# A change to a kernel

A Trainium2 kernel in raw Bass. Each change is traced through the code before it is run; then its result is given, and at the end why.

## The inputs

From the reference program:

~~~python
D_MODEL = 1024
BATCH = 1
SEQ = 256
DEPTH = 1
DEC_BATCH = 1
DEC_SEQ = 64
PAST_LEN = 512
CHUNK = 64
N_META = 16
N_HEADS = 8
N_KV = 2
Q_PER_KV = N_HEADS // N_KV
HEAD_DIM = 64
D_ATTN = N_HEADS * HEAD_DIM
D_KV = N_KV * HEAD_DIM
WINDOW = 128
WIN_CHUNKS = WINDOW // CHUNK
ROPE_DIM = HEAD_DIM // 4
ROPE_THETA = 500000.0
D_RNN = D_MODEL
N_RNN_BLOCKS = 8
RNN_BLOCK = D_RNN // N_RNN_BLOCKS
CONV_W = 4
LRU_C = 8.0
N_GROUPS = 4
EXPERTS_PER_GROUP = 4
N_EXPERTS = N_GROUPS * EXPERTS_PER_GROUP
TOP_K_INNER = 2
D_EXPERT = 512
ALPHA = (2 * DEPTH) ** 0.25
BETA = (8 * DEPTH) ** -0.25
LN_EPS = 1e-5
D_IN = D_ATTN + 2 * D_KV + 2 * D_RNN + 2 * D_MODEL
IN_SPLITS = (D_ATTN, D_ATTN + D_KV, D_ATTN + 2 * D_KV, D_ATTN + 2 * D_KV + D_RNN, D_ATTN + 2 * D_KV + 2 * D_RNN)
kernel_name = 'hybrid_swa_sink_rglru_hmoe_stream_step'
~~~

The reference program's inputs, by name, type and shape:

~~~text
x_prompt: float32 [1, 256, 1024]
x_sample: float32 [1, 64, 1024]
cache_meta_k: float32 [1, 1, 16, 2, 64]
cache_meta_v: float32 [1, 1, 16, 2, 64]
cache_win_k: float32 [1, 1, 128, 2, 64]
cache_win_v: float32 [1, 1, 128, 2, 64]
state_conv: float32 [1, 1, 3, 1024]
state_h: float32 [1, 1, 1024]
meta_tokens: float32 [16, 1024]
ln_in_g: float32 [1024]
ln_in_b: float32 [1024]
w_in: float32 [1, 1024, 4864]
b_gate: float32 [1, 2048]
attn_sinks: float32 [1, 8]
conv_w: float32 [1, 4, 1024]
conv_b: float32 [1, 1024]
w_rg_a: float32 [1, 8, 128, 128]
b_rg_a: float32 [1, 1024]
w_rg_x: float32 [1, 8, 128, 128]
b_rg_x: float32 [1, 1024]
lru_lambda: float32 [1, 1024]
w_branch_attn: float32 [1, 512, 1024]
w_branch_rnn: float32 [1, 1024, 1024]
w_out: float32 [1, 1024, 1024]
ln1_g: float32 [1, 1024]
ln1_b: float32 [1, 1024]
w_group: float32 [1, 1024, 4]
b_group: float32 [1, 4]
w_router: float32 [1, 1024, 4, 4]
b_router: float32 [1, 4, 4]
w_gate: float32 [1, 16, 1024, 512]
w_up: float32 [1, 16, 1024, 512]
w_down: float32 [1, 16, 512, 1024]
ln2_g: float32 [1, 1024]
ln2_b: float32 [1, 1024]
~~~

## The kernel

This version passes the check below. Parts that the changes do not touch are left out, as marked.

~~~python
from contextlib import ExitStack
import numpy as np
import concourse.bass as bass
from concourse import mybir
F32 = mybir.dt.float32
I32 = mybir.dt.int32
ALU = mybir.AluOpType
ACT = mybir.ActivationFunctionType
AX_X = mybir.AxisListType.X
P = 128
D = 1024
KD = D // P
SEQ, DEC, META = 256, 64, 16
NTOK = SEQ + DEC
# ... lines 15 to 18 left out
ROT = HD // 4
HALF = ROT // 2
# ... lines 21 to 23 left out
CONVW = 4
# ... lines 25 to 28 left out
NE = NG * EPG
# ... lines 30 to 32 left out
OUT_ROWS = (128, 128, DEC)
TP = META + SEQ
GAP = CONVW - 1
TW = TP + GAP + DEC
# ... lines 37 to 45 left out
RING = 6
# ... lines 47 to 51 left out
def const_layout():
    cols, at = {}, 0
# ... lines 54 to 95 left out
class Ring:
# ... lines 97 to 105 left out
    def claim(self, eng, name):
        _, free, n = self.sems(name)
# ... lines 108 to 110 left out
    def arrived(self, eng, name):
        full, _, n = self.sems(name)
        eng.wait_ge(full, n + 1)
        return self.bank(name)
    def emptied(self, eng, name):
        _, free, n = self.sems(name)
        eng.wait_ge(free, n + 1)
    def f_full(self, name):
        return self.sems(name)[0]
    def f_free(self, name):
        return self.sems(name)[1]
class Steps:
    def __init__(self, eng, sem):
        self.eng, self.sem, self.n = eng, sem, 0
# ... lines 125 to 128 left out
    def settle(self):
        self.eng.wait_ge(self.sem, self.n)
# ... lines 131 to 133 left out
CHUNKS = 5
# ... lines 135 to 138 left out
def chunk_blocks(c):
    if c == 4:
        return [(0, P), (P, DEC + META)]
    lo, hi, off = chunk_keys(c)
    out, at, end = [], 0, off + hi - lo
    while at < end:
        out.append((at, min(P, end - at)))
        at += P
    return out + [(end, META)]
def pe_fills():
# ... lines 149 to 157 left out
    gr = iter(range(KD))
    for c in range(CHUNKS + 1):
        if c < CHUNKS:
# ... lines 161 to 163 left out
        for _ in range(GR_AFTER[c]):
            m.append(("gr", next(gr)))
    for mm in range(KD):
        m += [("ga", mm), ("gr_gate", mm), ("pa", mm), ("pr", mm)]
    s.append("tail")
    for kind, j in OUT_ORDER:
        s += [(kind, j, h) for h in range(2)]
# ... lines 171 to 177 stand in the diff
        def sb(name, shape, dt=F32):
            return ctx.enter_context(nc.sbuf_tensor(name, shape, dt))
        def sem(name):
            return ctx.enter_context(nc.semaphore(name))
        EXP = KD * FE + KD * FE + KF * D
        slots = sb("expert_slots", [P, 3 * EXP])
        NWORK = 3 * D + KD * (NALL + META) + 2 * KD * NTOK + 4 * NTOK + 160
# ... lines 185 to 190 left out
        class Area:
            def __init__(self, tensor, base, end):
                self.t, self.at, self.end = tensor, base, end
            def take(self, *dims):
                n = int(np.prod(dims))
                ap = self.t[:, self.at:self.at + n]
                self.at += n
                assert self.at <= self.end, (self.at, self.end)
                if len(dims) == 2:
                    ap = ap.rearrange("p (a b) -> p a b", b=dims[1])
                if len(dims) == 3:
                    ap = ap.rearrange("p (a b c) -> p a b c", b=dims[1], c=dims[2])
                return ap
        def cst(name):
            return const[:, CC[name][0]:CC[name][1]]
        ident, before, ones = cst("ident"), cst("before"), cst("ones")
        scr = Area(slots, 0, 2 * EXP)
        qkv = scr.take(3, QKV)
        qT = scr.take(CHUNKS, 4 * CHUNK)
        kT = scr.take(NALL)
        kTs = scr.take(WIN + DEC + META)
        vM, vS, vW = scr.take(P), scr.take(P), scr.take(P)
        kW, kS = scr.take(P), scr.take(P)
        prob = [scr.take(4, 272), scr.take(4, 272)]
        pT = scr.take(3, 512)
        xpad = scr.take(KD, XPAD)
        xc = scr.take(KD, TW)
# ... lines 218 to 226 stand in the diff
                for i in range(3)]
        w_down = [slots[:, i * EXP + 2 * KD * FE:(i + 1) * EXP].rearrange("p (k f) -> p k f", f=D)
                  for i in range(3)]
        area = Area(work, 0, NWORK)
        rows = area.take(3, D)
        zT = area.take(KD, NALL + META)
        rnnT = area.take(KD, NTOK)
        attnT = area.take(4, NTOK)
        merged = area.take(KD, NTOK)
        z1T = rnnT
        ea = Area(work, 3 * D, NWORK)
        xg = [ea.take(D) for _ in range(3)]
        xT = [ea.take(KD, CAP) for _ in range(3)]
        yo = [ea.take(512) for _ in range(3)]
        th_a, hid_a, hT_a = ea.take(256), ea.take(256), ea.take(256)
        th_b, hid_b, hT_b, yo_b = ea.take(P), ea.take(P), ea.take(P), ea.take(256)
        gb = sb("norm_rows", [P, 2, D])
        mtmp = [[gb[:, i, NTOK * w:NTOK * w + NTOK] for w in range(2)] for i in range(2)]
        fin = Area(slots, 0, 3 * EXP)
        yg = [[fin.take(D) for _ in range(2)] for _ in range(3)]
# ... lines 247 to 253 left out
        mv = sm.take(3, 2)
        rstd = sm.take(3)
# ... lines 256 to 258 left out
        sp_t = [sm.take(KD) for _ in range(6)]
        mx, m_c, nm, es, rs, dn, rd = [sm.take(2, 4) for _ in range(7)]
# ... lines 261 to 267 left out
        weight = [sm.take(3) for _ in range(2)]
        exi, exo = rt.take(15), rt.take(15)
        g_top, tie_top, slot_f = rt.take(3), rt.take(3), rt.take(3)
        top, item_of, rank_of = ([rt.take(3) for _ in range(2)] for _ in range(3))
        g_hot, e_sel = rt.take(3, 4), rt.take(3, 4)
        hot = [rt.take(3, 4) for _ in range(2)]
        cross = rt.take(3, 4, 4)
        e_hot = [rt.take(3, NE) for _ in range(2)]
        e_sum2, rank, level, where = (rt.take(3, NE) for _ in range(4))
        count_e, ov, ov_end, base = (rt.take(NE) for _ in range(4))
        ov_cmp, ov_exp = rt.take(NOV, NE), rt.take(NOV)
        eps = cst("eps")
        def vc(name, i, n=1):
            return vcol[:, VEC[name][0] + i:VEC[name][0] + i + n]
        banks = [ctx.enter_context(nc.psum_tensor(f"bank{i}", [P, 512], F32)) for i in range(8)]
        names_m, names_s = pe_fills()
        M = Ring(banks[0:4], [sem(f"m_full{i}") for i in range(4)], [sem(f"m_free{i}") for i in range(4)], names_m)
        S = Ring(banks[4:8], [sem(f"s_full{i}") for i in range(4)], [sem(f"s_free{i}") for i in range(4)], names_s)
        TB, HB, TH, YB, BB = banks[0:2], banks[2:5], banks[5], banks[6], banks[7]
        z1_dram = nc.dram_tensor("z1_rows", [NTOK, D], F32, kind="Internal")
# ... lines 288 to 291 left out
        norm_in = sem("norm_in")
# ... lines 293 to 299 left out
        var_ready = sem("var_ready")
        std_ready = sem("std_ready")
        rows_ready = sem("rows_ready")
        scaled = sem("scaled")
# ... lines 304 to 315 stand in the diff
        kv_out = sem("kv_out")
        tail_out = sem("tail_out")
        z1_out = sem("z1_out")
        lg_exp_in, lg_exp = sem("lg_exp_in"), sem("lg_exp")
# ... lines 320 to 330 left out
        ha_full, ha_tanh, ha_half, ha_made = [sem(f"ha_{n}") for n in ("full", "tanh", "half", "made")]
# ... lines 332 to 334 left out
        hb_full, hb_tanh, hb_half, hb_made = [sem(f"hb_{n}") for n in ("full", "tanh", "half", "made")]
        htb_full, htb_made = sem("htb_full"), sem("htb_made")
        yb_full, yb_made, yb_out = sem("yb_full"), sem("yb_made"), sem("yb_out")
        y_written = sem("y_written")
        yg_in = [sem(f"yg_in{j}") for j in range(3)]
        out_done = sem("out_done")
        def word(eng, at, most):
            return eng.value_load(ctrl_i[0:1, at:at + 1] if isinstance(at, int) else ctrl_i[0:1, bass.ds(at, 1)],
# ... lines 343 to 367 left out
        def _(sp):
# ... lines 369 to 371 left out
            sp.dma_start(rows[:, 0, :], xp[0:P, :]).then_inc(x_in[0], 16)
            sp.dma_start(const[:], t["const"]).then_inc(const_in, 16)
            sp.dma_start(rows[:, 1, :], xp[P:2 * P, :]).then_inc(x_in[1], 16)
            sp.dma_start(rows[0:DEC, 2, :], xs).then_inc(x_in[2], 16)
            sp.dma_start(rows[DEC:DEC + META, 2, :], t["meta_tokens"]).then_inc(x_in[2], 16)
            def unit(u):
                if u >= RING:
                    unit_consumed(sp, u - RING)
                dst, done = ring[u % RING], unit_in[u % RING]
                wide = dst.rearrange("p (k n) -> p k n", n=256)
                if u == U_RG:
                    half = dst.rearrange("p (w n e) -> p w n e", w=2, e=P)
                    sp.dma_start(half[:, 0], t["w_rg_a"][0].rearrange("n c e -> c n e")).then_inc(done, 16)
                    sp.dma_start(half[:, 1], t["w_rg_x"][0].rearrange("n c e -> c n e")).then_inc(done, 16)
                elif u < U_MERGE:
                    col = 256 * u if u < U_RG else C_GR + 256 * (u - U_GR)
                    sp.dma_start(wide, w_in[:, :, col:col + 256]).then_inc(done, 16)
                elif u < U_OUT:
                    mp, kind = divmod(u - U_MERGE, 4)
                    cols = slice(256 * mp, 256 * mp + 256)
                    if kind < 2:
                        col = C_GL + D * kind + 256 * mp
                        sp.dma_start(wide, w_in[:, :, col:col + 256]).then_inc(done, 16)
                    elif kind == 2:
                        for g in range(NKV):
                            src = w_pa[256 * g:256 * g + 256, cols].rearrange("(c d) n -> d c n", d=HD)
                            sp.dma_start(wide[HD * g:HD * g + HD, 0:4], src).then_inc(done, 16)
                    else:
                        sp.dma_start(wide, w_pr[:, cols].rearrange("(k p) n -> p k n", p=P)).then_inc(done, 16)
                else:
                    c = 256 * (u - U_OUT)
                    sp.dma_start(wide, w_o[:, c:c + 256].rearrange("(k p) n -> p k n", p=P)).then_inc(done, 16)
            def load_hidden(e, s):
                src = (t["w_gate"][0, e:e + 1], t["w_up"][0, e:e + 1]) if isinstance(e, int) else \
                    (t["w_gate"][0, bass.ds(e, 1)], t["w_up"][0, bass.ds(e, 1)])
                sp.dma_start(w_gate[s], src[0].rearrange("o (k p) f -> p (o k) f", p=P)).then_inc(g_in[s], 16)
                sp.dma_start(w_up[s], src[1].rearrange("o (k p) f -> p (o k) f", p=P)).then_inc(u_in[s], 16)
            def load_down(e, s):
                src = t["w_down"][0, e:e + 1] if isinstance(e, int) else t["w_down"][0, bass.ds(e, 1)]
                sp.dma_start(w_down[s], src.rearrange("o (k p) f -> p (o k) f", p=P)).then_inc(d_in[s], 16)
            def expert(e, s):
                load_hidden(e, s)
# ... lines 414 to 420 stand in the diff
            expert(0, 0)
            for u in range(U_MERGE + 8, U_MERGE + 12):
                unit(u)
            expert(1, 1)
            for u in range(U_MERGE + 12, NUNIT):
                unit(u)
            for u in range(NUNIT - RING, NUNIT):
                unit_consumed(sp, u)
            expert(2, 2)
            with sp.Fori(1, NE // 3) as n:
                for s in range(3):
                    i = 3 * n + s
                    sp.wait_ge(hta_full, i - 2)
                    load_hidden(i, s)
                    sp.wait_ge(ya_full, i - 2)
                    load_down(i, s)
            sp.wait_ge(hta_full, NE - 3)
            load_hidden(NE - 1, 0)
            sp.wait_ge(ya_full, NE - 3)
            load_down(NE - 1, 0)
            sp.wait_ge(ctrl_done, 1)
            count = sp.value_load(ctrl_i[0:1, W_COUNT:W_COUNT + 1], min_val=0, max_val=NOV)
            with sp.If(count > 0):
                with sp.Fori(0, count) as v:
                    sp.wait_ge(ya_full, v + NE)
                    e = sp.value_load(ctrl_i[0:1, bass.ds(v, 1)], min_val=0, max_val=NE - 1)
                    expert(e, 1)
            for j, dst in enumerate((y_prompt[0, 0:P, :], y_prompt[0, P:SEQ, :], y_sample[0])):
                sp.wait_ge(rows_ready, 7 + j)
                sp.dma_start(dst, rows[0:OUT_ROWS[j], j, :]).then_inc(out_done, 16)
            sp.wait_ge(out_done, 48)
            sp.wait_ge(kv_out, 96)
            sp.wait_ge(tail_out, 64)
        @block.gpsimd
        def _(pool):
# ... lines 456 to 464 left out
            pool.dma_start(vrow[a:b, :], t["state_h"][0, 0].rearrange("(c p) -> c p", p=P)).then_inc(vec_in, 16)
# ... lines 466 to 471 left out
            pool.dma_start(kS[DEC:DEC + META, :], t["cache_meta_k"][0, 0].rearrange(flat)).then_inc(cache_in, 16)
            pool.dma_start(vS[DEC:DEC + META, :], t["cache_meta_v"][0, 0].rearrange(flat)).then_inc(cache_in, 16)
# ... lines 474 to 484 left out
            for j in range(3):
                n = TILE_ROWS[j]
                nc.gpsimd.tensor_scalar(rows[0:n, j, :], rows[0:n, j, :], ALPHA, None, ALU.mult).then_inc(scaled, 1)
            M.emptied(pool, ("qkv", 2, 2))
            pool.dma_start(vM[0:META, :], qkv[DEC:DEC + META, 2, QKV - P:QKV]).then_inc(vm_in, 16)
# ... lines 490 to 510 left out
            for j in range(3):
                n = OUT_ROWS[j]
                nc.gpsimd.tensor_scalar(rows[0:n, j, :], rows[0:n, j, :], ALPHA, None, ALU.mult).then_inc(rows_scaled2, 1)
# ... lines 514 to 529 left out
            for j in range(3):
                for k in range(2):
                    nc.gpsimd.indirect_dma_start(
                        out=yg[j][k][0:OUT_ROWS[j], :], out_offset=None, in_=y_dram[:, :],
                        in_offset=bass.IndirectOffsetOnAxis(ap=slot_i[0:OUT_ROWS[j], k, j:j + 1], axis=0))\
                        .then_inc(yg_in[j], 16)
        @block.tensor
        def _(pe):
# ... lines 538 to 545 left out
            for j in range(3):
                n = TILE_ROWS[j]
                pe.wait_ge(rows_ready, j + 1)
# ... lines 549 to 564 left out
            nc.tensor.transpose(b[:, 0:NVEC], vrow[0:NVEC, :], ident[0:NVEC, 0:NVEC]).then_inc(S.f_full("vec"), 1)
# ... lines 566 to 602 left out
            def scores(c):
                for g in range(4):
# ... lines 605 to 608 left out
                    if c < 4:
                        lo, hi, _ = chunk_keys(c)
# ... lines 611 to 615 left out
            def attend(c):
# ... lines 617 to 624 left out
                for i in range(len(blocks)):
                    M.emptied(pe, ("PT", c, i))
                if c == 0:
                    pe.wait_ge(vm_in, 16)
                for kv in range(NKV):
                    for half in range(2):
                        g = 2 * kv + half
                        for i, (at, n) in enumerate(blocks):
# ... lines 633 to 642 left out
            for name in (("QT", 0), ("QT", 1), ("QT", 2), "KT", "KS"):
                M.emptied(pe, name)
            gr = iter(range(KD))
            for c in range(CHUNKS + 1):
                if c < CHUNKS:
# ... lines 648 to 650 left out
                for _ in range(GR_AFTER[c]):
                    cc = next(gr)
                    chan(U_GR + cc // 2, cc, ("gr", cc), lambda k: zT[:, k, META:NALL], KD)
            for m in range(KD):
                u = U_MERGE + 4 * (m // 2)
                fills = ((0, "ga", lambda k: zT[:, k, META:NALL], KD), (1, "gr_gate", lambda k: zT[:, k, META:NALL], KD),
                         (2, "pa", lambda k: attnT[:, k, :], 4), (3, "pr", lambda k: rnnT[:, k, :], KD))
                for o, name, rhs, kk in fills:
# ... lines 659 to 665 stand in the diff
            nc.tensor.transpose(b[0:64, 0:P], stage, ident).then_inc(S.f_full("tail"), 1)
            pe.wait_ge(merge_made, KD)
            for kind, j in OUT_ORDER:
                n = OUT_ROWS[j]
                if kind == "z1T":
                    pe.wait_ge(rows_ready, 3 + j + 1)
# ... lines 672 to 685 left out
            for j in range(3):
                n = OUT_ROWS[j]
                for h in range(2):
                    S.emptied(pe, ("z1T", j, h))
# ... lines 690 to 711 left out
            def turn(i, s, n):
                pe.wait_ge(xg_in[s], 16 * (n + 1))
                wait_past(pe, xt_made, i)
                for h in range(2):
                    for k in range(4):
                        mm = nc.tensor.transpose(TB[h][:, k * CAP:k * CAP + CAP], xg[s][0:CAP, P * (4 * h + k):P * (4 * h + k) + P],
                                                 ident[0:CAP, 0:CAP])
# ... lines 719 to 724 left out
            def hidden(i, s, n):
                pe.wait_ge(xt_made, i + 1)
                pe.wait_ge(g_in[s], 16 * (n + 1))
                tiles(HB[s], slice(0, 256), lambda k: xT[s][:, k, 0:FIRST],
                      lambda k, j: w_gate[s][:, k, 256 * j:256 * j + 256], KD, FIRST)
                pe.wait_ge(u_in[s], 16 * (n + 1))
                tiles(HB[s], slice(256, 512), lambda k: xT[s][:, k, 0:FIRST],
                      lambda k, j: w_up[s][:, k, 256 * j:256 * j + 256], KD, FIRST).then_inc(ha_full, 1)
            def down(i, s, n):
                pe.wait_ge(d_in[s], 16 * (n + 1))
                pe.wait_ge(hta_made, i + 1)
                wait_past(pe, ya_made, i)
                tiles(YB, slice(0, 512), lambda k: hT_a[:, P * (k % 2) + FIRST * (k // 2):P * (k % 2) + FIRST * (k // 2) + FIRST],
                      lambda k, j: w_down[s][:, k, 512 * j:512 * j + 512], KF, FIRST).then_inc(ya_full, 1)
            def turn_hidden(i):
                pe.wait_ge(ha_made, i + 1)
                for h in range(2):
# ... lines 742 to 747 stand in the diff
                pe.wait_ge(hb_made, b + 1)
                nc.tensor.transpose(BB[:, 2 * P:3 * P], hid_b, ident).then_inc(htb_full, 1)
                pe.wait_ge(d_in[s], 16 * (n + 1))
                pe.wait_ge(htb_made, b + 1)
                tiles(BB, slice(0, 256), lambda k: hT_b[:, REST * k:REST * k + REST],
# ... lines 753 to 758 left out
            def round_of(n, first):
                for s in range(3):
                    i = 3 * n + s
                    hidden(i, s, n)
                    if not (first and s == 0):
                        down(i - 1, (s - 1) % 3, n if s else n - 1)
                    turn(i + 1, (s + 1) % 3, n + (s + 1) // 3)
                    maybe_rest(i, s, n)
                    turn_hidden(i)
            turn(0, 0, 0)
# ... lines 769 to 776 stand in the diff
            count, total = overflow_words(pe)
            with pe.If(count > 0):
                with pe.Fori(0, count) as v:
                    turn(v + NE, 1, v + NE // 3)
# ... lines 781 to 783 left out
                    down(v + NE, 1, v + NE // 3)
        @block.scalar
        def _(act):
            step = Steps(act, act_step)
            run = nc.scalar.activation
            def norm_rows_load(g, b):
                for i, name in enumerate((g, b)):
                    row = t[name] if len(t[name].shape) == 2 else t[name].rearrange("(o d) -> o d", o=1)
                    act.dma_start(gb[:, i, :], row.to_broadcast([P, D])).then_inc(norm_in, 16)
            def deviation(i, j, n):
                act.wait_ge(var_ready, 3 * i + j + 1)
                run(rstd[0:n, j:j + 1], mv[0:n, j, 1:2], ACT.Sqrt, bias=eps[0:n, :], scale=1.0).then_inc(std_ready, 1)
# ... lines 796 to 799 left out
            for j in range(3):
                n = TILE_ROWS[j]
                for h in range(2):
                    b = S.arrived(act, ("zT", j, h)).rearrange("p (k n) -> p k n", n=P)
                    if j == 2:
                        nc.scalar.copy(zT[:, 4 * h:4 * h + 4, 0:META], b[:, :, DEC:DEC + META])
                    at = META + P * j
                    nc.scalar.copy(zT[:, 4 * h:4 * h + 4, at:at + n], b[:, :, 0:n]).then_inc(S.f_free(("zT", j, h)), 1)
            for j in range(3):
                n = TILE_ROWS[j]
                for u in range(3):
# ... lines 811 to 816 left out
                    nc.scalar.copy(dst, src).then_inc(M.f_free(("qkv", j, u)), 1)
# ... lines 818 to 821 left out
            run(sp_t[1], sp_t[0], ACT.Exp, scale=-1.0).then_inc(lam_exp, 1)
            for c in range(KD):
                b = M.arrived(act, ("xr", c))
                nc.scalar.copy(xpad[:, c, GAP:GAP + TP], b[:, 0:TP])
                nc.scalar.copy(xpad[:, c, TP + 2 * GAP:XPAD], b[:, TP:NALL]).then_inc(M.f_free(("xr", c)), 1)
            for j in range(3):
                n = OUT_ROWS[j]
                b = M.arrived(act, ("QT", j)).rearrange("p (c x q) -> p x c q", c=4, q=CHUNK)
                for x in range(n // CHUNK):
                    cp = nc.scalar.copy(qT[:, 2 * j + x, :].rearrange("p (c q) -> p c q", q=CHUNK), b[:, x])
                cp.then_inc(M.f_free(("QT", j)), 1)
            b = M.arrived(act, "KT")
            nc.scalar.copy(kT, b[:, 0:NALL]).then_inc(M.f_free("KT"), 1)
            b = M.arrived(act, "KS")
            nc.scalar.copy(kTs, b[:, 0:WIN + DEC + META]).then_inc(M.f_free("KS"), 1)
            act.wait_ge(cols_ready, 1)
            for c in range(KD):
                b = M.arrived(act, ("r", c))
                step(run(th_r[:, c % 2, :], b[:, 0:TW], ACT.Tanh, bias=hba[:, c:c + 1], scale=0.5))
                act.wait_ge(act_step, step.n)
                run(dec[:, c, :], th_r[:, c % 2, :], ACT.Exp, bias=nsp4[:, c:c + 1], scale=nsp4[:, c:c + 1])\
                    .then_inc(M.f_free(("r", c)), 1)
                run(inp[:, c, :], th_r[:, c % 2, :], ACT.Tanh, bias=sp4[:, c:c + 1], scale=sp4[:, c:c + 1])
# ... lines 845 to 850 stand in the diff
                off = chunk_keys(c)[2] if c < 4 else 0
                for g in range(4):
                    b = S.arrived(act, ("S", c, g))
# ... lines 854 to 859 stand in the diff
                    exps(c)
                if c >= 1:
                    for i, (_, n) in enumerate(chunk_blocks(c - 1)):
                        b = M.arrived(act, ("PT", c - 1, i))
# ... lines 864 to 879 stand in the diff
                if m >= 2:
                    act.wait_ge(merge_made, m - 1)
                for w, name in enumerate(("ga", "gr_gate")):
                    b = M.arrived(act, (name, m))
                    run(mtmp[m % 2][w], b[:, 0:NTOK], ACT.Tanh, bias=hbg[:, KD * w + m:KD * w + m + 1], scale=0.5)\
                        .then_inc(M.f_free((name, m)), 1)
            act.wait_ge(merge_made, KD)
            norm_rows_load("ln1_g", "ln1_b")
            def turned(j):
                act.wait_ge(rows_ready, 3 + j + 1)
                n = OUT_ROWS[j]
                act.dma_start(z1_dram[P * j:P * j + n, :], rows[0:n, j, :]).then_inc(z1_out, 16)
                for h in range(2):
                    b = S.arrived(act, ("z1T", j, h)).rearrange("p (k n) -> p k n", n=P)
                    nc.scalar.copy(z1T[:, 4 * h:4 * h + 4, P * j:P * j + n], b[:, :, 0:n])\
                        .then_inc(S.f_free(("z1T", j, h)), 1)
# ... lines 896 to 903 left out
            run(exo, exi, ACT.Exp).then_inc(lg_exp, 1)
            def gate_tanh(i, s):
                act.wait_ge(ha_full, i + 1)
                run(th_a, HB[s][:, 0:256], ACT.Tanh, scale=0.5).then_inc(ha_tanh, 1)
            def rows_out(i, s, n):
                act.wait_ge(ya_full, i + 1)
                wait_past(act, y_out[s], 32 * n)
                nc.scalar.copy(yo[s], YB[:, :]).then_inc(ya_made, 1)
                act.wait_ge(ya_made, i + 1)
                for h in range(2):
                    cols = slice(512 * h, 512 * h + 512)
                    dst = y_dram[i * CAP:i * CAP + FIRST, cols] if isinstance(i, int) else \
                        y_dram[bass.ds(i * CAP, FIRST), cols]
                    act.dma_start(dst, yo[s][FIRST * h:FIRST * h + FIRST, :]).then_inc(y_out[s], 16)
            def rest(i, b):
                act.wait_ge(hb_full, b + 1)
                run(th_b, BB[:, 0:P], ACT.Tanh, scale=0.5).then_inc(hb_tanh, 1)
# ... lines 921 to 927 stand in the diff
                        y_dram[bass.ds(i * CAP + FIRST, REST), cols]
                    act.dma_start(dst, yo_b[REST * j:REST * j + REST, :]).then_inc(yb_out, 16)
            def maybe_rest(i):
                has, b = rest_words(act, i)
# ... lines 932 to 937 stand in the diff
                    gate_tanh(i, s)
                    if not (first and s == 0):
                        rows_out(i - 1, (s - 1) % 3, n if s else n - 1)
                    maybe_rest(i)
# ... lines 942 to 949 stand in the diff
            with act.If(count > 0):
                with act.Fori(0, count) as v:
                    gate_tanh(v + NE, 1)
                    rest(v + NE, total + v)
                    rows_out(v + NE, 1, v + NE // 3)
# ... lines 955 to 959 left out
            nc.scalar.copy(th_a[:, 0:1], ident[:, 0:1]).then_inc(y_written, 1)
            for j in range(3):
                deviation(2, j, OUT_ROWS[j])
        @block.vector
        def _(dve):
            step = Steps(dve, dve_step)
            V = nc.vector
            tt, stt, ts = V.tensor_tensor, V.scalar_tensor_tensor, V.tensor_scalar
            def alone(inst):
                step(inst)
                step.settle()
            def moments(j, n):
                for h in range(2):
                    step(V.bn_stats(stats[0:n, j, 6 * h:6 * h + 6], rows[0:n, j, 512 * h:512 * h + 512]))
# ... lines 974 to 987 stand in the diff
                    moments(j, TILE_ROWS[j])
                if j > 0:
                    normed(0, j - 1, TILE_ROWS[j - 1])
            b = S.arrived(dve, "vec")
            V.tensor_copy(vcol, b[:, 0:NVEC]).then_inc(S.f_free("vec"), 1)
            S.emptied(dve, "vec")
            alone(ts(sp_t[1], vc("lam", 0, KD), -1.0, None, ALU.mult))
            tt(sp_t[0], sp_t[1], vc("lam", 0, KD), ALU.max).then_inc(lam_ready, 1)
            step(ts(hba, vc("b_a", 0, KD), 0.5, None, ALU.mult))
            step(ts(hbx, vc("b_x", 0, KD), 0.5, None, ALU.mult))
            step(ts(hbg, vc("b_gate", 0, 2 * KD), 0.5, None, ALU.mult))
# ... lines 999 to 1005 stand in the diff
                    M.emptied(dve, ("qkv", j, u))
                heads = qkv[0:n, j, 0:(NH + NKV) * HD].rearrange("p (h d) -> p h d", d=HD)
                x1, x2 = heads[:, :, 0:HALF], heads[:, :, HALF:ROT]
                cos = cst("cos")[0:n, HALF * j:HALF * j + HALF].unsqueeze(1).to_broadcast([n, NH + NKV, HALF])
                sin = cst("sin")[0:n, HALF * j:HALF * j + HALF].unsqueeze(1).to_broadcast([n, NH + NKV, HALF])
                for out, a, b in ((0, x1, cos), (1, x2, sin), (2, x2, cos), (3, x1, sin)):
                    step(tt(rot[out][0:n], a, b, ALU.mult))
                step.settle()
                step(tt(x1, rot[0][0:n], rot[1][0:n], ALU.subtract))
                step.settle()
                tt(x2, rot[2][0:n], rot[3][0:n], ALU.add).then_inc(roped, 1)
                dve.wait_ge(roped, j + 1)
            dve.wait_ge(lam_exp, 1)
            alone(ts(sp_t[2], sp_t[1], 2.0, None, ALU.add))
            alone(V.reciprocal(sp_t[2], sp_t[2]))
            alone(tt(sp_t[2], sp_t[2], sp_t[1], ALU.mult))
            alone(tt(sp_t[3], sp_t[2], sp_t[2], ALU.mult))
            alone(ts(sp_t[4], sp_t[3], 1.0 / 17, None, ALU.mult))
            for k in (15, 13, 11, 9, 7, 5, 3):
                alone(stt(sp_t[4], sp_t[4], 1.0 / k, sp_t[3], ALU.add, ALU.mult))
            alone(stt(sp_t[4], sp_t[4], 1.0, sp_t[2], ALU.add, ALU.mult))
            alone(ts(sp_t[5], vc("lam", 0, KD), -1.0, 0.0, ALU.mult, ALU.max))
            alone(stt(sp_t[5], sp_t[4], 2.0, sp_t[5], ALU.mult, ALU.add))
            alone(ts(sp4, sp_t[5], 0.5 * LRU_C, None, ALU.mult))
            ts(nsp4, sp_t[5], -0.5 * LRU_C, None, ALU.mult).then_inc(cols_ready, 1)
            for c in range(0, KD, 2):
                for q in (c, c + 1):
                    M.emptied(dve, ("xr", q))
                    step(ts(xc[:, q, :], xpad[:, q, 0:TW], vc("conv_w", q), vc("conv_b", q), ALU.mult, ALU.add))
                for j in range(1, CONVW):
                    for q in (c, c + 1):
                        dve.wait_ge(dve_step, step.n if j == CONVW - 1 and q > c else step.n - 1)
                        inst = stt(xc[:, q, :], xpad[:, q, j:j + TW], vc("conv_w", KD * j + q), xc[:, q, :], ALU.mult, ALU.add)
                        if j < CONVW - 1:
                            step(inst)
                        else:
                            inst.then_inc(conv_made, 1)
            for c in range(0, KD, 2):
# ... lines 1044 to 1055 stand in the diff
                    step(V.memset(prob[1][:, :, 0:chunk_keys(3)[2]], 0.0))
                n = sum(k for _, k in chunk_blocks(c)) - (chunk_keys(c)[2] if c < 4 else 0)
                k = c % 2
                for g in range(4):
                    b = S.arrived(dve, ("S", c, g))
                    step(V.tensor_reduce(mx[:, k, g:g + 1], b[:, 0:n], AX_X, ALU.max))
                step.settle()
                alone(stt(m_c[:, k, :], mx[:, k, :], HD ** -0.5, sink, ALU.mult, ALU.max))
                alone(ts(nm[:, k, :], m_c[:, k, :], -1.0, None, ALU.mult))
                tt(m_c[:, k, :], sink, m_c[:, k, :], ALU.subtract).then_inc(max_ready, 1)
            def softmax_norm(c):
                k = c % 2
                dve.wait_ge(exp_made, c + 1)
                for g in range(4):
                    S.emptied(dve, ("S", c, g))
                alone(tt(dn[:, k, :], rs[:, k, :], es[:, k, :], ALU.add))
                alone(V.reciprocal(rd[:, k, :], dn[:, k, :]))
                n = sum(w for _, w in chunk_blocks(c))
# ... lines 1074 to 1081 stand in the diff
                    softmax_norm(c)
                if c >= 1:
# ... lines 1084 to 1110 stand in the diff
            V.tensor_copy(stage[:, 56:64], gate_i[:, :, TW - 1]).then_inc(tail_staged, 1)
            dve.wait_ge(zero_out, 16 * (NITEM - 1))
            dve.wait_ge(yb_out, 16)
            for m in range(KD):
                for w, (gate, proj) in enumerate((("ga", "pa"), ("gr_gate", "pr"))):
                    M.emptied(dve, (gate, m))
                    b = M.arrived(dve, (proj, m))
                    stt(mtmp[m % 2][w], mtmp[m % 2][w], 1.0, b[:, 0:NTOK], ALU.add, ALU.mult)\
                        .then_inc(M.f_free((proj, m)), 1)
                for proj in ("pa", "pr"):
                    M.emptied(dve, (proj, m))
                tt(merged[:, m, :], mtmp[m % 2][0], mtmp[m % 2][1], ALU.add).then_inc(merge_made, 1)
            b = S.arrived(dve, "tail")
            V.tensor_copy(stage_rows[0:64, :], b[0:64, 0:P]).then_inc(S.f_free("tail"), 1)
            dve.wait_ge(scaled, 3)
            for j in range(3):
                n = OUT_ROWS[j]
                for h in range(2):
                    half = rows[0:n, j, 512 * h:512 * h + 512]
                    b = S.arrived(dve, ("out", j, h))
                    stt(half, b[0:n, :], 0.5, half, ALU.mult, ALU.add).then_inc(S.f_free(("out", j, h)), 1)
                    S.emptied(dve, ("out", j, h))
                moments(j, n)
                normed(1, j, n)
            def bc(ap, *shape):
                return ap.to_broadcast([P, *shape])
            def first_max(src, top, hot):
                alone(V.tensor_reduce(top, src, AX_X, ALU.max))
                alone(tt(hot, src, bc(top.unsqueeze(2), 3, 4), ALU.is_equal))
                alone(tt(hot, hot, bc(cst("tie").unsqueeze(1), 3, 4), ALU.mult))
                alone(V.tensor_reduce(tie_top, hot, AX_X, ALU.max))
                alone(tt(hot, hot, bc(tie_top.unsqueeze(2), 3, 4), ALU.is_equal))
# ... lines 1143 to 1145 left out
            V.tensor_copy(logit[0:DEC, 2, :], b[0:DEC, 40:60]).then_inc(S.f_free("logits"), 1)
# ... lines 1147 to 1161 left out
            tt(exi[:, 12:15], top[1], top[0], ALU.subtract).then_inc(lg_exp_in, 1)
# ... lines 1163 to 1168 left out
            tt(e_sum, e_sum, bc(cst("valid").unsqueeze(2), 3, NE), ALU.mult).then_inc(chosen, 1)
# ... lines 1170 to 1178 left out
            V.tensor_copy(count_e, b[:, 3 * NE:4 * NE]).then_inc(S.f_free("ranks"), 1)
# ... lines 1180 to 1219 left out
            tt(ctrl_i[:, W_BEFORE:W_TOTAL], ov_end, ov, ALU.subtract).then_inc(ctrl_done, 1)
# ... lines 1221 to 1229 left out
            def silu(i, th, out, gate, up, tanh, half, made):
                dve.wait_ge(tanh, i + 1)
                stt(th, th, 1.0, gate, ALU.add, ALU.mult).then_inc(half, 1)
                dve.wait_ge(half, i + 1)
                stt(out, th, 0.5, up, ALU.mult, ALU.mult).then_inc(made, 1)
# ... lines 1235 to 1260 left out
            count, total = overflow_words(dve)
            with dve.If(count > 0):
                with dve.Fori(0, count) as v:
                    columns(v + NE, 1)
                    silu_first(v + NE, 1)
# ... lines 1266 to 1278 stand in the diff
          "b_group", "w_router", "b_router", "w_gate", "w_up", "w_down", "ln2_g", "ln2_b"]
OUTPUTS = [(1, SEQ, D), (1, DEC, D), (1, 1, META, NKV, HD), (1, 1, META, NKV, HD), (1, 1, WIN, NKV, HD),
           (1, 1, WIN, NKV, HD), (1, 1, GAP, D), (1, 1, D), (1, 1, DEC, NKV, HD), (1, 1, DEC, NKV, HD),
           (1, 1, GAP, D), (1, 1, D)]
def kernel(**inputs):
# ... lines 1284 to 1287 left out
    for name in INPUTS:
        arrays[f"in_{name}"] = np.ascontiguousarray(inputs[name])
# ... lines 1290 to 1296 left out
~~~

## The check

Each version is built for the chip and then run in the instruction-level simulator with its race detector on. The run must end, and the outputs must be finite and agree with the reference within bounds. A version can fail by a data race, a semaphore race, a deadlock, NaN or inf, wrong values, a read of memory that it has not written, or a refusal by the build. The simulator fills memory that was never written with NaN and refuses most reads of bytes that still belong to an earlier tile. The race detector takes semaphore waits and drains, with what follows from them, as order. Queue order serves between TensorE's matmuls and transposes, except in the row-tile case below; on another engine it does not order a compute instruction's write after an earlier compute instruction's read, whatever the distance. It also counts as data races, when nothing orders them, two engines on one PSUM bank and 32-partition quadrant, reads included; two matmuls from different row tiles of one tiling mode into one bank and quadrant; and two Pool instructions in which different Q7 cores both read or both write the same 16 partitions, the cores being counted from each operand's start partition. A wait on an engine's compute instruction covers its earlier compute instructions. Most reads of SBUF or PSUM bytes last written under another tensor's name are refused, padding included.

## Change 1, to the kernel above

~~~diff
--- before.py
+++ after.py
@@ -171,7 +171,8 @@
     s += ["logits", "ranks", "index"]
     return m, s
 OUT_ORDER = (("out", 0), ("out", 1), ("z1T", 0), ("out", 2), ("z1T", 1), ("z1T", 2))
-GR_AFTER = [2, 2, 1, 1, 2, 0]
+GR_AFTER = [4, 1, 1, 1, 1, 0]
+GELU_AT = [c for c in range(CHUNKS) if sum(GR_AFTER[:c]) < 4 <= sum(GR_AFTER[:c + 1])]
 def build(nc, t, outs):
     (y_prompt, y_sample, meta_k, meta_v, win_k, win_v, conv_p, h_p, new_k, new_v, conv_s, h_s) = outs
     with ExitStack() as ctx:
@@ -218,9 +219,11 @@
         dec = scr.take(KD, TW)
         inp = scr.take(KD, TW)
         gate_i = scr.take(KD, TW)
+        gel_at = scr.at
         th_r = scr.take(2, TW)
-        den = scr.take(2, TW)
-        gel = [scr.take(NTOK) for _ in range(2)]
+        asq = scr.take(2, TW)
+        rot_t = scr.take(4, 80)
+        gel = slots[:, gel_at:gel_at + 4 * NTOK].rearrange("p (c n) -> p c n", n=NTOK)
         ring = [slots[:, 2 * EXP + i * UNIT:2 * EXP + (i + 1) * UNIT] for i in range(RING)]
         w_gate = [slots[:, i * EXP:i * EXP + KD * FE].rearrange("p (k f) -> p k f", f=FE) for i in range(3)]
         w_up = [slots[:, i * EXP + KD * FE:i * EXP + 2 * KD * FE].rearrange("p (k f) -> p k f", f=FE)
@@ -304,12 +307,12 @@
         roped = sem("roped")
         side_keys = sem("side_keys")
         conv_made = sem("conv_made")
-        gate_prod = sem("gate_prod")
+        asq_made, gate_prod = sem("asq_made"), sem("gate_prod")
         sqrt_made = sem("sqrt_made")
         max_ready = sem("max_ready")
         exp_made = sem("exp_made")
         prob_ready = sem("prob_ready")
-        gelu_sq, gelu_cube, gelu_tanh = [sem(f"gelu_{n}") for n in ("sq", "cube", "tanh")]
+        gelu_sq, gelu_cube, gelu_tanh, gelu_done = [sem(f"gelu_{n}") for n in ("sq", "cube", "tanh", "done")]
         rnn_made = sem("rnn_made")
         tail_staged = sem("tail_staged")
         merge_made = sem("merge_made")
@@ -414,7 +417,7 @@
                 load_down(e, s)
             for u in range(U_MERGE + 8):
                 unit(u)
-            sp.wait_ge(rnn_made, 4)
+            sp.wait_ge(rnn_made, 2)
             M.emptied(sp, ("PV", CHUNKS - 1))
             sp.wait_ge(tail_staged, 1)
             sp.wait_ge(kv_out, 16 * 6)
@@ -659,7 +662,7 @@
                     if m == 0 and o == 2:
                         M.emptied(pe, ("PV", CHUNKS - 1))
                     if m == 0 and o == 3:
-                        pe.wait_ge(rnn_made, 4)
+                        pe.wait_ge(rnn_made, 2)
                     chan(u + o, m, (name, m), rhs, kk)
             pe.wait_ge(tail_staged, 1)
             b = S.claim(pe, "tail")
@@ -742,6 +745,7 @@
                     mm = nc.tensor.transpose(TH[:, P * h:P * h + P], hid_a[:, P * h:P * h + P], ident)
                 mm.then_inc(hta_full, 1)
             def rest(s, n, b):
+                pe.wait_ge(yb_made, b + 1)
                 tiles(BB, slice(0, P), lambda k: xT[s][:, k, FIRST:CAP], lambda k, j: w_gate[s][:, k, P * j:P * j + P], KD, REST)
                 tiles(BB, slice(P, 2 * P), lambda k: xT[s][:, k, FIRST:CAP], lambda k, j: w_up[s][:, k, P * j:P * j + P], KD, REST)\
                     .then_inc(hb_full, 1)
@@ -769,8 +773,8 @@
             round_of(0, True)
             with pe.Fori(1, NE // 3) as n:
                 round_of(n, False)
+            down(NE - 2, 2, NE // 3 - 1)
             hidden(NE - 1, 0, NE // 3)
-            down(NE - 2, 2, NE // 3 - 1)
             maybe_rest(NE - 1, 0, NE // 3)
             turn_hidden(NE - 1)
             down(NE - 1, 0, NE // 3)
@@ -845,6 +849,11 @@
                 b = M.arrived(act, ("i", c))
                 run(gate_i[:, c, :], b[:, 0:TW], ACT.Tanh, bias=hbx[:, c:c + 1], scale=0.5)\
                     .then_inc(M.f_free(("i", c)), 1)
+                if c % 2:
+                    if c > 1:
+                        act.wait_ge(gate_prod, c // 2)
+                    M.emptied(act, ("r", c))
+                    run(asq[:, :, :], dec[:, c - 1:c + 1, :], ACT.Square).then_inc(asq_made, 1)
             def exps(c):
                 act.wait_ge(max_ready, c + 1)
                 n = sum(k for _, k in chunk_blocks(c))
@@ -854,6 +863,9 @@
                     run(prob[c % 2][:, g, off:n], b[:, 0:n - off], ACT.Exp, bias=nm[:, c % 2, g:g + 1], scale=HD ** -0.5,
                         accum_out=rs[:, c % 2, g:g + 1]).then_inc(S.f_free(("S", c, g)), 1)
                 run(es[:, c % 2, :], m_c[:, c % 2, :], ACT.Exp).then_inc(exp_made, 1)
+            def gelu_inner(h):
+                act.wait_ge(gelu_cube, h + 1)
+                run(gel, gel, ACT.Tanh, scale=(2.0 / np.pi) ** 0.5).then_inc(gelu_tanh, 1)
             gr = iter(range(KD))
             for c in range(CHUNKS + 1):
                 if c < CHUNKS:
@@ -864,16 +876,21 @@
                         if i == 0 and c >= 2:
                             M.arrived(act, ("PV", c - 2))
                         nc.scalar.copy(pT[0:n, i, :], b[0:n, :]).then_inc(M.f_free(("PT", c - 1, i)), 1)
+                if c == 0:
+                    act.wait_ge(gate_prod, 4)
+                    run(inp[:, :, :], inp[:, :, :], ACT.Sqrt, scale=0.25).then_inc(sqrt_made, 1)
+                if c == GELU_AT[0] + 1:
+                    gelu_inner(0)
                 for _ in range(GR_AFTER[c]):
                     cc = next(gr)
                     b = M.arrived(act, ("gr", cc))
-                    if cc >= 2:
-                        M.emptied(act, ("gr", cc - 2))
-                    run(gel[cc % 2], b[:, 0:NTOK], ACT.Square, scale=0.044715 ** 0.5).then_inc(gelu_sq, 1)
-                    act.wait_ge(gelu_cube, cc + 1)
-                    run(gel[cc % 2], gel[cc % 2], ACT.Tanh, scale=(2.0 / np.pi) ** 0.5).then_inc(gelu_tanh, 1)
-            act.wait_ge(gate_prod, 4)
-            run(inp[:, :, :], inp[:, :, :], ACT.Sqrt, scale=0.5).then_inc(sqrt_made, 1)
+                    nc.scalar.copy(rnnT[:, cc, :], b[:, 0:NTOK]).then_inc(M.f_free(("gr", cc)), 1)
+                    if cc % 4 == 3:
+                        M.emptied(act, ("gr", cc))
+                        if cc > 3:
+                            act.wait_ge(gelu_done, 1)
+                        run(gel, rnnT[:, cc - 3:cc + 1, :], ACT.Square, scale=0.044715 ** 0.5).then_inc(gelu_sq, 1)
+            gelu_inner(1)
             for m in range(KD):
                 if m == 0:
                     act.wait_ge(rows_ready, 3)
@@ -921,7 +938,7 @@
                 act.wait_ge(yb_full, b + 1)
                 act.wait_ge(yb_out, 16 + 64 * b)
                 nc.scalar.copy(yo_b, BB[:, 0:256]).then_inc(yb_made, 1)
-                act.wait_ge(yb_made, b + 1)
+                act.wait_ge(yb_made, b + 2)
                 for j in range(4):
                     cols = slice(256 * j, 256 * j + 256)
                     dst = y_dram[i * CAP + FIRST:(i + 1) * CAP, cols] if isinstance(i, int) else \
@@ -932,6 +949,7 @@
                 with act.If(has > 0):
                     rest(i, b)
             act.wait_ge(route_done, 1)
+            nc.scalar.copy(yo_b[:, 0:1], ident[:, 0:1]).then_inc(yb_made, 1)
             def round_of(n, first):
                 for s in range(3):
                     i = 3 * n + s
@@ -942,8 +960,8 @@
             round_of(0, True)
             with act.Fori(1, NE // 3) as n:
                 round_of(n, False)
+            rows_out(NE - 2, 2, NE // 3 - 1)
             gate_tanh(NE - 1, 0)
-            rows_out(NE - 2, 2, NE // 3 - 1)
             maybe_rest(NE - 1)
             rows_out(NE - 1, 0, NE // 3)
             count, total = overflow_words(act)
@@ -974,14 +992,14 @@
                 step.settle()
                 V.bn_aggr(mv[0:n, j, :], stats[0:n, j, :]).then_inc(var_ready, 1)
             def normed(i, j, n):
+                if j == 0:
+                    dve.wait_ge(norm_in, 32 * (i + 1))
+                dve.wait_ge(var_ready, 3 * i + j + 1)
+                step(stt(rows[0:n, j, :], rows[0:n, j, :], mv[0:n, j, 0:1], gb[0:n, 0, :], ALU.subtract, ALU.mult))
                 dve.wait_ge(std_ready, 3 * i + j + 1)
                 alone(V.reciprocal(rstd[0:n, j:j + 1], rstd[0:n, j:j + 1]))
-                dve.wait_ge(var_ready, 3 * i + j + 1)
-                alone(ts(rows[0:n, j, :], rows[0:n, j, :], mv[0:n, j, 0:1], rstd[0:n, j:j + 1], ALU.subtract, ALU.mult))
-                if j == 0:
-                    dve.wait_ge(norm_in, 32 * (i + 1))
-                alone(tt(rows[0:n, j, :], rows[0:n, j, :], gb[0:n, 0, :], ALU.mult))
-                tt(rows[0:n, j, :], rows[0:n, j, :], gb[0:n, 1, :], ALU.add).then_inc(rows_ready, 1)
+                stt(rows[0:n, j, :], rows[0:n, j, :], rstd[0:n, j:j + 1], gb[0:n, 1, :], ALU.mult, ALU.add)\
+                    .then_inc(rows_ready, 1)
             for j in range(4):
                 if j < 3:
                     dve.wait_ge(x_in[j], 16 if j < 2 else 32)
@@ -999,7 +1017,7 @@
             step(V.memset(xpad[:, :, 0:GAP], 0.0))
             states = vc("state_conv", 0, GAP * KD).rearrange("p (j c) -> p c j", c=KD)
             step(V.tensor_copy(xpad[:, :, TP + GAP:TP + 2 * GAP], states))
-            rot = [gel[0][:, 80 * i:80 * i + 80].rearrange("p (h d) -> p h d", d=HALF) for i in range(4)]
+            rot = [rot_t[:, i, :].rearrange("p (h d) -> p h d", d=HALF) for i in range(4)]
             for j in range(3):
                 n = TILE_ROWS[j]
                 for u in range(3):
@@ -1044,12 +1062,9 @@
                 for q in (c, c + 1):
                     M.emptied(dve, ("i", q))
                 two = slice(c, c + 2)
-                alone(ts(den[:, :, :], inp[:, two, :], 1.0, None, ALU.add))
-                step(V.reciprocal(den[:, :, :], den[:, :, :]))
                 step(stt(gate_i[:, two, :], gate_i[:, two, :], 1.0, xc[:, two, :], ALU.add, ALU.mult))
-                step.settle()
-                tt(inp[:, two, :], inp[:, two, :], den[:, :, :], ALU.mult).then_inc(gate_prod, 1)
-                dve.wait_ge(gate_prod, c // 2 + 1)
+                dve.wait_ge(asq_made, c // 2 + 1)
+                stt(inp[:, two, :], asq[:, :, :], 1.0, inp[:, two, :], ALU.add, ALU.mult).then_inc(gate_prod, 1)
             def softmax_max(c):
                 if c == 3:
                     M.arrived(dve, ("PT", 1, 0))
@@ -1074,8 +1089,31 @@
                 for g in range(4):
                     inst = ts(prob[k][:, g, 0:n], prob[k][:, g, 0:n], rd[:, k, g:g + 1], None, ALU.mult)
                 inst.then_inc(prob_ready, 1)
+            def recurrence(c):
+                if c == 0:
+                    dve.wait_ge(sqrt_made, 1)
+                two = slice(c, c + 2)
+                last = TP + GAP - 1
+                step(tt(inp[:, two, :], inp[:, two, :], gate_i[:, two, :], ALU.mult))
+                step(V.memset(dec[:, two, last:last + 1], 0.0))
+                step.settle()
+                alone(V.tensor_copy(inp[:, two, last:last + 1], vc("state_h", c, 2).unsqueeze(2)))
+                for q in (c, c + 1):
+                    step(V.tensor_tensor_scan(gate_i[:, q, :], dec[:, q, :], inp[:, q, :], 0.0, ALU.mult, ALU.add))
+            def gelu_cubes(h):
+                dve.wait_ge(gelu_sq, h + 1)
+                M.emptied(dve, ("gr", 4 * h + 3))
+                stt(gel, gel, 1.0, rnnT[:, 4 * h:4 * h + 4, :], ALU.add, ALU.mult).then_inc(gelu_cube, 1)
+            def branch(h):
+                four = slice(4 * h, 4 * h + 4)
+                dve.wait_ge(gelu_tanh, h + 1)
+                stt(rnnT[:, four, :], gel, 1.0, rnnT[:, four, :], ALU.add, ALU.mult).then_inc(gelu_done, 1)
+                dve.wait_ge(gelu_done, h + 1)
+                step.settle()
+                step(stt(rnnT[:, four, 0:SEQ], gate_i[:, four, META:TP], 0.5, rnnT[:, four, 0:SEQ], ALU.mult, ALU.mult))
+                stt(rnnT[:, four, SEQ:NTOK], gate_i[:, four, TP + GAP:TW], 0.5, rnnT[:, four, SEQ:NTOK], ALU.mult, ALU.mult)\
+                    .then_inc(rnn_made, 1)
             dve.wait_ge(sink_in, 32)
-            gr = iter(range(KD))
             for c in range(CHUNKS + 1):
                 if c < CHUNKS:
                     softmax_max(c)
@@ -1084,27 +1122,14 @@
                     b = M.arrived(dve, ("PV", c - 1))
                     V.tensor_copy(attnT[:, :, CHUNK * (c - 1):CHUNK * c], b[:, 0:256].rearrange("p (h q) -> p h q", q=CHUNK))\
                         .then_inc(M.f_free(("PV", c - 1)), 1)
-                for _ in range(GR_AFTER[c]):
-                    cc = next(gr)
-                    b = M.arrived(dve, ("gr", cc))
-                    dve.wait_ge(gelu_sq, cc + 1)
-                    stt(gel[cc % 2], gel[cc % 2], 1.0, b[:, 0:NTOK], ALU.add, ALU.mult).then_inc(gelu_cube, 1)
-                    dve.wait_ge(gelu_tanh, cc + 1)
-                    stt(rnnT[:, cc, :], gel[cc % 2], 1.0, b[:, 0:NTOK], ALU.add, ALU.mult).then_inc(M.f_free(("gr", cc)), 1)
-            dve.wait_ge(sqrt_made, 1)
-            for c in range(0, KD, 2):
-                two = slice(c, c + 2)
-                alone(tt(inp[:, two, :], inp[:, two, :], gate_i[:, two, :], ALU.mult))
-                last = TP + GAP - 1
-                step(V.memset(dec[:, two, last:last + 1], 0.0))
-                step(V.tensor_copy(inp[:, two, last:last + 1], vc("state_h", c, 2).unsqueeze(2)))
-                step.settle()
-                for q in (c, c + 1):
-                    step(V.tensor_tensor_scan(gate_i[:, q, :], dec[:, q, :], inp[:, q, :], 0.0, ALU.mult, ALU.add))
-                step.settle()
-                step(stt(rnnT[:, two, 0:SEQ], gate_i[:, two, META:TP], 0.5, rnnT[:, two, 0:SEQ], ALU.mult, ALU.mult))
-                stt(rnnT[:, two, SEQ:NTOK], gate_i[:, two, TP + GAP:TW], 0.5, rnnT[:, two, SEQ:NTOK], ALU.mult, ALU.mult)\
-                    .then_inc(rnn_made, 1)
+                if c < 4:
+                    recurrence(2 * c)
+                if c == GELU_AT[0] + 1:
+                    gelu_cubes(0)
+                if c == GELU_AT[0] + 2:
+                    branch(0)
+            gelu_cubes(1)
+            branch(1)
             for k, at in ((0, TP), (1, XPAD - GAP)):
                 V.tensor_copy(stage[:, 24 * k:24 * k + 24].rearrange("p (j c) -> p c j", c=KD), xpad[:, :, at:at + GAP])
             V.tensor_copy(stage[:, 48:56], gate_i[:, :, TP - 1])
@@ -1266,13 +1291,15 @@
                     rest(total + v)
                     hidden_columns(v + NE)
             dve.wait_ge(rows_scaled2, 3)
-            for j in range(3):
-                n = OUT_ROWS[j]
-                dve.wait_ge(yg_in[j], 32)
-                for k in range(2):
-                    alone(stt(rows[0:n, j, :], yg[j][k][0:n, :], weight[k][0:n, j:j + 1], rows[0:n, j, :], ALU.mult, ALU.add))
-                moments(j, n)
-                normed(2, j, n)
+            for j in range(4):
+                if j < 3:
+                    n = OUT_ROWS[j]
+                    dve.wait_ge(yg_in[j], 32)
+                    for k in range(2):
+                        alone(stt(rows[0:n, j, :], yg[j][k][0:n, :], weight[k][0:n, j:j + 1], rows[0:n, j, :], ALU.mult, ALU.add))
+                    moments(j, n)
+                if j > 0:
+                    normed(2, j - 1, OUT_ROWS[j - 1])
 INPUTS = ["x_prompt", "x_sample", "cache_meta_k", "cache_meta_v", "cache_win_k", "cache_win_v", "state_conv", "state_h",
           "meta_tokens", "ln_in_g", "ln_in_b", "w_in", "b_gate", "attn_sinks", "conv_w", "conv_b", "w_rg_a", "b_rg_a",
           "w_rg_x", "b_rg_x", "lru_lambda", "w_branch_attn", "w_branch_rnn", "w_out", "ln1_g", "ln1_b", "w_group",
~~~

### Trace

1. The hunks, in order.
- `GR_AFTER` becomes [4,1,1,1,1,0]; new `GELU_AT`.
- Scratch: `den` is replaced by `asq`; `rot_t` is new; `gel` is one 4-channel view laid at `gel_at`, over `th_r`/`asq`.
- Semaphores: `asq_made` and `gelu_done` added.
- SP and PE: `rnn_made` waits go from 4 to 2.
- PE `rest`: new wait on `yb_made`. PE tail: `down(NE-2)` moves before `hidden(NE-1)`.
- ACT: Square of `dec` into `asq`; `gelu_inner`; the Sqrt moves into trip 0 with scale 0.25; gr banks are copied to `rnnT`.
- ACT `rest`: `yb_made` wait is b+2, after an initial increment; tail reordered.
- DVE: `normed` reordered; `rot` moved; gate product, recurrence and gelu split up; last norm loop pipelined.

2. Constants. The sum of `GR_AFTER` is 8, so `next(gr)` never runs dry. For c=0, 0 < 4 <= 4 holds; for c=1, 4 < 4 fails. Thus `GELU_AT` = [0]: the inner tanh and `gelu_cubes(0)` fall in trip 1, `branch(0)` in trip 2. The second group's cc=7 falls in trip 4. `pe_fills` and the PE, ACT loops all use the same list, so ring indices agree.

3. Overlay. TW = 272+3+64 = 339. `th_r` is 678 words and `asq` is 678, so 1356 from `gel_at`. `gel` is 4*320 = 1280, short of `rot_t` at 1356. Old tail was 678+678+640; the new one is 678+678+320, smaller. `rot_t` has rows of 80 = 10 heads * 8, as `rot` needs.
Can the first gel Square overwrite `th_r` still being read by the earlier ACT Tanh, or `asq` being read by DVE? Queue order on ACT is no cover. ACT first does `act.wait_ge(gate_prod, 4)`; the fourth product waits `asq_made` 4, whose Square follows the last `th_r` read. Both reads are covered.

4. Gate arithmetic. With u = sp4(th+1), `dec` = a = exp(-u) and `inp` = tanh(u) = (1-a²)/(1+a²). The new product (a²+1)*tanh(u) is 1-a², and Sqrt with 0.25 gives half its root. The old t/(1+t) = (1-a²)/2 with 0.5 gives the same half root. The values agree.

5. Gate ordering. At c=1 ACT waits `M.emptied(act, ("r", 1))`, covering both `dec` channels. At c=3, 5, 7 it waits `gate_prod` 1, 2, 3 before rewriting `asq`. DVE waits `asq_made` c//2+1, which also covers the `inp` Tanh. The removed `gate_prod` self-wait protected nothing still shared: the next pair uses other channels. Sqrt waits for 4, hence for every product and preceding `gate_i` step.

6. Recurrence. `recurrence(0)` waits `sqrt_made`. The multiply and the `dec` memset are steps, then settled; only afterwards is the `inp` column at 274 replaced by `state_h`, with `alone`. The scans therefore see all three results, and the `gate_i` they overwrite has been read. Trips 0 to 3 cover channels 0-1, 2-3, 4-5, 6-7.

7. Gelu group 0. ACT copies four banks to `rnnT`, waits `M.emptied(act, ("gr", 3))`, squares to `gel`, and `gelu_sq` becomes 1. DVE trip 1 forms (0.044715x²+1)x and increments `gelu_cube`; ACT does the tanh; DVE trip 2 forms (tanh+1)x and increments `gelu_done`. It then waits for that and settles the scans before multiplying by 0.5*`gate_i`. By then `recurrence(0)` and `recurrence(2)` have run, so channels 0-3 exist.
Could group 1's Square, in trip 4, overwrite `gel` under the reader? `act.wait_ge(gelu_done, 1)` orders it. Group 1 finishes after the loop with counts of 2 each, and `rnn_made` reaches 2 exactly.

8. Is there a cycle over trips?
- Trip 0: DVE finishes the products before `softmax_max(0)`; ACT does `exps(0)`, Sqrt, then frees four gr banks. DVE norm and recurrence need only these.
- Trip 1: DVE max(1) and norm(1) meet `exps(1)`; ACT copies PT(0), PE can make PV(0), DVE copies it and makes cube 1, and ACT's waiting tanh goes on.
- Trip 4: `gelu_done` is already 1 from trip 2.
- After the loop: `gelu_cubes(1)` needs `gelu_sq` 2 from ACT trip 4, and `gelu_inner(1)` then needs the cube.
No trip waits for a later one. The PE call lines for scores and attend are left out.

9. PSUM. gr banks are now read by ACT alone, and its `f_free` increment comes with the copy, one per fill as before. DVE no longer touches them; its reads move to `rnnT` in SBUF. PE `claim` thus waits for the sole reader.

10. `normed`. (x-mean)*g, then *rstd+b, is the same formula. `norm_in` is awaited before the first `gb` read. The first `stt` has no settle of its own, but `alone(reciprocal)` waits the whole step count. `var_ready` covers the `bn_stats` reads before the in-place write.
The last loop runs `moments(j)` before `normed(2, j-1)`, with separate `stats` and `mv` rows per j. ACT deviation j needs only `var_ready` 7+j, so the pipeline moves on. j=3 does only the last norm, and `rows_ready` reaches 9 as SP expects.

11. `yb_made`. ACT's one-column copy brings it to 1. PE rest(0) waits 1; ACT rest(0) brings 2 and waits b+2 = 2 before its DMA. With b=1 PE waits 2, the completion of the earlier BB read. The overflow loop uses total+v in the same way.
Does the one-column write hit live data? With CAP=96, as the shapes imply, `yo_b` lies inside old `merged`, and `route_done` precedes the copy. That increment's own line is left out. The later full copy follows through `hb_full`.

12. Tail reorder. PE `down(14)` needs `hta_made` 15 from item 14's transposes, already issued, and `ya_made` 14 from ACT's `rows_out(13)`. ACT `rows_out(14)` needs `ya_full` 15, which PE now issues first; `gate_tanh(15)` then needs `ha_full` 16. Both queues changed alike. DVE's silu of 15 waits on the later tanh and blocks neither.

13. `rnn_made` for SP and PE: the second count follows both halves of `rnnT` and all scans, so expert weights cannot land on a live `gel` or `gate_i`. The `stage` copies of `gate_i` come after `branch(1)` settled the scans, and SP additionally waits `tail_staged`.

14. Weighing. No fault has appeared. The riskiest access is ACT's first Square into `gel` over `th_r` and `asq`; `act.wait_ge(gate_prod, 4)` closes it. Some risk remains in left-out lines around `route_done` and the two extra semaphores. The forecast is that the version passes.

Verdict before the run: it passes the check (chance of passing: 85 in 100).

### Result

The version passed the check.

## Why change 1 passed

A near version deadlocked:

~~~text
DeadlockException: Deadlock detected!
simulate(): machine quiescent with 7 timeline(s) still parked — deadlock:
  The program has branches, so an instruction said to be still to come may never run.
  Core 0: SP is stuck at I-96 (EventSemaphore, just before kernel.py:410): rnn_made (Sem155) is 2 and must be >= 4. Everything found on this core that adds to it has run; DVE I-4236 (TensorScalarPtr, kernel.py:1114) is the last in program order.
  Core 0: ACT is stuck at I-3192 (Activation, kernel.py:901): m_full3 (Sem103) is 19 and must be >= 20. PE I-1152 (Matmult, kernel.py:576) would add 1, but comes 8 instructions after I-1144, where PE is stuck; 3 more instructions would add to it.
[cut]
~~~

From that version to this one:

~~~diff
--- before.py
+++ after.py
@@ -418,5 +418,5 @@
             for u in range(U_MERGE + 8):
                 unit(u)
-            sp.wait_ge(rnn_made, 4)
+            sp.wait_ge(rnn_made, 2)
             M.emptied(sp, ("PV", CHUNKS - 1))
             sp.wait_ge(tail_staged, 1)
~~~

The count to get right is `rnn_made`. The old loop added to it once per channel pair, four times. The new code adds once per call of `branch(h)`, which runs only as `branch(0)` and `branch(1)`, so its final value is 2. SP's `sp.wait_ge(rnn_made, 2)` and PE's `pe.wait_ge(rnn_made, 2)` match that, and the second increment still follows the writes of both `rnnT` halves. This rule comes from the code: a threshold above all increments never opens.

The near version kept `sp.wait_ge(rnn_made, 4)`. Its message says `rnn_made` "is 2 and must be >= 4" and that every increment found has run. By then SP has issued only the units of `range(U_MERGE + 8)`, so the merge weights beyond them never load. PE is therefore likely stuck on such a unit at I-1144 (the message is cut and does not name its wait), and ACT waits for `m_full3` to reach 20, which PE's later matmul would supply.

The overlay of `gel` on `th_r` and `asq` holds by `act.wait_ge(gate_prod, 4)`: the fourth product waits for the fourth Square, queued after the last `th_r` read, and itself reads `asq`.

On a chip. No chip run of this version is shown, and a pass in the simulator leaves that open.

The trace in hindsight. The forecast was right. Step 7 decided it with "`rnn_made` reaches 2 exactly", and step 13 tied that count to both waits; step 14 ranked the `gel` overlay as riskier. The recount agrees on 339, 678, 1356 and 1280 words, `GELU_AT` = [0], CAP = 96 and `yo_b` inside the old `merged`. Step 8 rested on PE's left-out calls, step 11 on the left-out line by `route_done` and PE's left-out overflow call, and step 12 on the left-out DVE order for item 15. The pass settles for this run that none of these races or deadlocks in the simulator, and that the two extra semaphores build.

To carry over. When a change regroups a producing loop so that each increment covers more channels, count the increments again and compare every engine's wait on that semaphore with the new total, a DMA-issuing engine's included. Then check that the last increment still follows all the data.
